# A change to a kernel

A Trainium2 kernel in Tile for eight cores. Each change is traced through the code before it is run; then its result is given, and at the end why.

## The inputs

From the reference program:

~~~python
D_MODEL = 1024
BATCH = 1
SEQ = 256
DEPTH = 1
N_ATTN_HEADS = 8
HEAD_DIM = 64
ATTN_WIDTH = N_ATTN_HEADS * HEAD_DIM
ROT_DIM = HEAD_DIM // 4
ROPE_THETA = 500000.0
MOBA_BLOCK = 256
MOBA_TOP_K = 3
Q_CHUNK = 64
SSM_WIDTH = D_MODEL // 2
SSM_GROUP = 16
N_SSM_GROUPS = SSM_WIDTH // SSM_GROUP
SSM_STATE = 64
DT_MIN = 1e-3
DT_MAX = 1e-1
D_FF = 2816
CONV_WIDTH = 3
IN_WIDTH = 3 * ATTN_WIDTH + SSM_WIDTH + 2 * D_MODEL
LN_EPS = 1e-5
DEEPNORM_ALPHA = (2.0 * DEPTH) ** 0.25
DEEPNORM_BETA = (8.0 * DEPTH) ** -0.25
NEG_INF = -1e30
kernel_name = 'moba_s5_gated_hybrid_deepnorm_block'
~~~

The reference program's inputs, by name, type and shape, before any split over the cores:

~~~text
x: bfloat16 [1, 256, 1024]
w_in: bfloat16 [1, 1024, 4096]
w_attn_proj: bfloat16 [1, 512, 1024]
ssm_a_re: bfloat16 [1, 32, 64]
ssm_a_im: bfloat16 [1, 32, 64]
ssm_log_dt: bfloat16 [1, 32]
ssm_b_re: bfloat16 [1, 32, 64, 16]
ssm_b_im: bfloat16 [1, 32, 64, 16]
ssm_c_re: bfloat16 [1, 32, 16, 64]
ssm_c_im: bfloat16 [1, 32, 16, 64]
ssm_d: bfloat16 [1, 32, 16]
w_glu: bfloat16 [1, 512, 512]
w_ssm_proj: bfloat16 [1, 512, 1024]
w_out: bfloat16 [1, 1024, 1024]
ln1_g: bfloat16 [1, 1024]
ln1_b: bfloat16 [1, 1024]
w_up: bfloat16 [1, 1024, 5632]
conv_w: bfloat16 [1, 3, 5632]
conv_b: bfloat16 [1, 5632]
w_down: bfloat16 [1, 2816, 1024]
ln2_g: bfloat16 [1, 1024]
ln2_b: bfloat16 [1, 1024]
~~~

## The kernel

This version passes the check below.

~~~python
import contextlib
import math
import ml_dtypes
import numpy as np
from concourse import bass, mybir
AX = ("core_a", "core_b", "hbm")
BF = mybir.dt.bfloat16
F32 = mybir.dt.float32
I32 = mybir.dt.int32
ACT = mybir.ActivationFunctionType
ALU = mybir.AluOpType
XAX = mybir.AxisListType.X
GROUPS = [list(range(8))]
ALPHA = 2.0 ** 0.25
EPS = 1e-5
L = 4
NCH = 256 // L
NKV = L + 1 + NCH
PIECES = [(0, 8), (8, 8), (16, 6)]
TWO_PI = 2.0 * math.pi
PI_SAFE = 3.1415925
C_COS, C_SIN = 0, 64
NCF = 128
def input_shard_spec():
    return {
        "w_attn_proj": (None, None, AX),
        "w_ssm_proj": (None, None, AX),
        "w_out": (None, None, AX),
        "w_down": (None, None, AX),
        "ssm_a_re": (None, AX, None),
        "ssm_a_im": (None, AX, None),
        "ssm_log_dt": (None, AX),
        "ssm_b_re": (None, AX, None, None),
        "ssm_b_im": (None, AX, None, None),
        "ssm_c_re": (None, AX, None, None),
        "ssm_c_im": (None, AX, None, None),
        "ssm_d": (None, AX, None),
    }
def _const_tables():
    cf = np.zeros((128, NCF), np.float32)
    inv = 500000.0 ** (-np.arange(0, 16, 2, dtype=np.float32) / np.float32(16))
    ang = np.arange(256, dtype=np.float32)[:, None] * inv[None, :].astype(np.float32)
    cs = np.concatenate([np.cos(ang), np.cos(ang)], axis=1)
    sn = np.concatenate([np.sin(ang), np.sin(ang)], axis=1)
    cf[:, C_COS:C_COS + 64] = cs.reshape(2, 128, 1, 16).repeat(2, 2).transpose(1, 0, 2, 3).reshape(128, 64)
    cf[:, C_SIN:C_SIN + 64] = sn.reshape(2, 128, 1, 16).repeat(2, 2).transpose(1, 0, 2, 3).reshape(128, 64)
    cb = np.zeros((128, 512), np.float32)
    cb[:, 0:128] = np.eye(128)
    cb[:, 128:256] = np.where(np.arange(128)[None, :] > np.arange(128)[:, None], -1e30, 0.0)
    hi = np.float32(ml_dtypes.bfloat16(ALPHA))
    cb[:, 256:384] = np.eye(128) * hi
    cb[:, 384:512] = np.eye(128) * np.float32(ml_dtypes.bfloat16(ALPHA - hi))
    return cf, cb.astype(ml_dtypes.bfloat16)
def kernel(tc, ins, outs):
    nc = tc.nc
    V, S, G, T, SP = nc.vector, nc.scalar, nc.gpsimd, nc.tensor, nc.sync
    cf_np, cb_np = _const_tables()
    cf_d = nc.inline_tensor(cf_np, name="const_f32")
    cb_d = nc.inline_tensor(cb_np, name="const_bf16")
    ENG = mybir.EngineType
    with (
        tc.manual_schedule(engines={ENG.PE, ENG.DVE, ENG.Activation, ENG.Pool, ENG.SP}),
        tc.sbuf_pool(name="sb", bufs=1) as P,
        tc.psum_pool(name="pt", bufs=2) as PT,
        tc.psum_pool(name="pm", bufs=6) as PM,
        contextlib.ExitStack() as comm,
    ):
        def sb(name, shape, dt=BF):
            return P.tile(shape, dt, name=name, tag=name)
        def ptr(name, shape):
            return PT.tile(shape, BF, name=name, tag="pt")
        def pmm(name, shape=(128, 512)):
            return PM.tile(list(shape), F32, name=name, tag="pm")
        P4 = "R (p j) f -> S (R p) j f"
        PT2 = "R p f -> S p R f"
        yg = sb("yg", [128, 2, 4, 128])
        ag = sb("ag", [128, 4, 256])
        wsg = sb("wsg", [128, 8, 8], F32)
        mg = sb("mg", [128, 2, 8, 128])
        rr = sb("rr", [128, 2, 8, 128])
        sg = sb("sg", [128, 8, 2], F32)
        ac0 = sb("ac0", [128, PIECES[0][1], 256])
        ac1, ac2 = ([sb("ac%d%d" % (t, a), [128, PIECES[t][1], 128]) for a in range(2)] for t in (1, 2))
        sg2 = sb("sg2", [128, 8, 2], F32)
        wdg = sb("wdg", [128, 8, 24], F32)
        rr2 = sb("rr2", [128, 2, 8, 128])
        gathered = [yg, ag, wsg, mg, rr, sg, ac0, *ac1, *ac2, wdg, sg2, rr2]
        def exchange(parts, behind=(), between=None):
            sent = [send(*p) for p in parts]
            for tile_ in behind:
                G.memset(tile_, 0.0)
            for n, x in enumerate(sent):
                take(x)
                if n == 0 and between is not None:
                    between()
        ones = sb("ones", [128, 512])
        V.memset(ones[:], 1.0)
        epst = sb("epst", [128, 1], F32)
        V.memset(epst[:], EPS)
        stp = sb("stp", [128, 3, NCH], F32)
        for i, v in enumerate((1.0, 4.0, 1.0)):
            V.memset(stp[:, i, :], float(L) if i == 1 else v)
        kv = sb("kv", [128, NKV], F32)
        V.tensor_tensor_scan(kv[:, 0:L + 1], stp[:, 0, 0:L + 1], stp[:, 2, 0:L + 1], -1.0, ALU.mult, ALU.add)
        V.tensor_tensor_scan(kv[:, L + 1:], stp[:, 0, :], stp[:, 1, :], -float(L), ALU.mult, ALU.add)
        warm = sb("warm", [1, 8], F32)
        xs = sb("xs", [128, 2, 1024])
        ldt = sb("ldt", [128, 2])
        are = sb("are", [128, 2])
        aim = sb("aim", [128, 2])
        bre = sb("bre", [128, 2, 2, 16])
        cri = sb("cri", [64, 2, 64])
        dsk = sb("dsk", [64, 1])
        cb = sb("cb", [128, 512])
        cf = sb("cf", [128, NCF], F32)
        SP.dma_start(out=xs[:, 0, :], in_=ins["x"][0][0:128, :])
        SP.dma_start(out=are[:], in_=ins["ssm_a_re"][0].flatten().rearrange("(t q) -> q t", q=128))
        SP.dma_start(out=xs[:, 1, :], in_=ins["x"][0][128:256, :])
        ldv = ins["ssm_log_dt"][0].rearrange("(t g) -> g t", g=2)
        S.dma_start(out=ldt[0:64, :], in_=ldv[0].partition_broadcast(64))
        S.dma_start(out=cb[:, 0:128], in_=cb_d[:, 0:128])
        S.activation(warm[:, 0:1], ones[0:1, 0:1], ACT.Exp)
        for c, nm in enumerate(("ssm_b_re", "ssm_b_im")):
            S.dma_start(out=bre[:, c], in_=ins[nm][0].rearrange("(t g) p h -> (g p) t h", g=2))
        G.dma_start(out=aim[:], in_=ins["ssm_a_im"][0].flatten().rearrange("(t q) -> q t", q=128))
        G.dma_start(out=ldt[64:128, :], in_=ldv[1].partition_broadcast(64))
        cc = comm.enter_context(tc.collective(replica_groups=GROUPS, shared_outs=[t_[:] for t_ in gathered], sems=18))
        slots = iter(cc.sems)
        def send(out, in_, pat):
            slot = next(slots)
            sizes = {"sizes": {"p": 16}} if pat is P4 else {}
            inc = cc.remote_dma_broadcast_einops(out, in_, remote_sem=slot, repeat=pat, **sizes)
            return slot, inc, out
        def take(sent):
            slot, inc, out = sent
            cc.wait_inc(slot, inc, acquire=[out])
        for c, nm in enumerate(("ssm_c_re", "ssm_c_im")):
            G.dma_start(out=cri[:, c], in_=ins[nm][0].rearrange("g h p -> (g h) p"))
        G.dma_start(out=cf[:], in_=cf_d[:, :])
        G.dma_start(out=dsk[:], in_=ins["ssm_d"][0].rearrange("g h -> (g h)").unsqueeze(1))
        G.dma_start(out=cb[:, 128:512], in_=cb_d[:, 128:512])
        kT = sb("kT", [64, L + 1, 64])
        V.memset(kT[:, 0, :], 0.0)
        wbd = sb("wbd", [128, 2, 2, L, 64])
        cpbd = sb("cpbd", [128, 2, 2, L + 1, 64])
        for w in (wbd, cpbd):
            V.memset(w[:].rearrange("p a b c d -> p (a b c d)").bitcast(F32), 0.0)
        cri2 = sb("cri2", [64, 2, 2, 64])
        G.tensor_copy(cri2[:], cri[:].unsqueeze(2).to_broadcast([64, 2, 2, 64]))
        lnb = sb("lnb", [128, 8])
        lbp = sb("lbp", [128, 8, 32])
        G.memset(lbp[:], 0.0)
        cw = sb("cw", [128, 3, 8], F32)
        V.memset(cw[:], 0.0)
        gbs = sb("gbs", [128, 2, 384])
        G.memset(gbs[:, :, 352:384], 0.0)
        gb_bc = sb("gb_bc", [128, 1024])
        wsd = sb("wsd", [128, 24], F32)
        V.memset(wsd[:], 0.0)
        ub = sb("ub", [128, 3, 2, 258])
        pid = SP.partition_id()
        w_in = ins["w_in"][0]
        wqkv = sb("wqkv", [128, 8, 3, 64])
        wu = sb("wu", [128, 8, 64])
        def load_win(dst, col, n):
            SP.dma_start(out=dst, in_=w_in[:, bass.ds(pid * n + col, n)].rearrange("(q j) n -> q j n", j=8))
        load_win(wqkv[:, :, 0, :], 0, 64)
        load_win(wqkv[:, :, 1, :], 512, 64)
        load_win(wu[:], 1536, 64)
        load_win(wqkv[:, :, 2, :], 1024, 64)
        wg = sb("wg", [128, 8, 2, 128])
        for i in range(2):
            load_win(wg[:, :, i, :], 2048 + 1024 * i, 128)
        lnc = sb("lnc", [128, 1])
        cwr = sb("cwr", [8, 352])
        rows = sb("rows", [128, 2, 128])
        SP.dma_start(out=lnc[:], in_=ins["ln1_g"][0][bass.ds(pid * 128, 128)].unsqueeze(1))
        SP.dma_start(out=lnb[:], in_=ins["ln1_b"][0].rearrange("(q j) -> q j", j=8))
        def cwv(ap):
            return ap.rearrange("k (i n) -> i k n", i=2)[:, :, bass.ds(pid * 352, 352)]
        SP.dma_start(out=cwr[0:6, :], in_=cwv(ins["conv_w"][0]))
        SP.dma_start(out=cwr[6:8, :], in_=cwv(ins["conv_b"][:, :]))
        wa = sb("wa", [128, 4, 128])
        SP.dma_start(out=wa[:], in_=ins["w_attn_proj"][0].rearrange("(q j) n -> q j n", j=4))
        wglu = sb("wglu", [128, 4, 512])
        SP.dma_start(out=wglu[:], in_=ins["w_glu"][0].rearrange("(q j) n -> q j n", j=4))
        ws = sb("ws", [128, 4, 128])
        SP.dma_start(out=ws[:], in_=ins["w_ssm_proj"][0].rearrange("(q j) n -> q j n", j=4))
        xo = sb("xo", [128, 2, 128])
        SP.dma_start(out=xo[:], in_=ins["x"][0][:, bass.ds(pid * 128, 128)].rearrange("(a p) n -> p a n", p=128))
        wout = sb("wout", [128, 8, 128])
        SP.dma_start(out=wout[:], in_=ins["w_out"][0].rearrange("(q j) n -> q j n", j=8))
        wup = sb("wup", [128, 8, 2, 352])
        def load_up(i, h, gate=G):
            rows_ = slice(2 * h, 2 * h + 2)
            if gate is not None:
                gate.memset(wup[0:1, 2 * h:2 * h + 1, i, 0:1], 0.0)
            SP.dma_start(
                out=wup[:, rows_, i, :],
                in_=ins["w_up"][0][:, bass.ds(pid * 352 + 2816 * i, 352)].rearrange("(q j) n -> q j n", j=8)[:, rows_, :],
            )
        load_up(0, 0, None)
        load_up(0, 1, None)
        wdn = [sb("wdn%d" % t, [128, J, 128]) for t, (j0, J) in enumerate(PIECES)]
        wdv = ins["w_down"][0].rearrange("(r f) n -> r f n", r=8)
        def load_wdn(t, gate=G):
            j0, J = PIECES[t]
            gate.memset(wdn[t][0:1, 0:1, 0:1], 0.0)
            SP.dma_start(out=wdn[t][:], in_=wdv[:, 16 * j0:16 * (j0 + J), :].rearrange("r (p j) n -> r p (j n)", j=J))
        ident = cb[:, 0:128]
        mask = cb[:, 128:256]
        cosv = cf[:, C_COS:C_COS + 64].rearrange("p (a i r) -> p a i r", a=2, i=2)
        sinv = cf[:, C_SIN:C_SIN + 64].rearrange("p (a i r) -> p a i r", a=2, i=2)
        pf = pmm("pf")
        def keep_clock(n):
            for _ in range(n):
                T.matmul(pf[:], lhsT=ones[:, 0:128], rhs=ones[:], start=True, stop=True)
        keep_clock(9)
        dt_t = sb("dt_t", [128, 2], F32)
        S.activation(dt_t[:], ldt[:], ACT.Exp)
        den = sb("den", [128, 4, 2], F32)
        th = sb("th", [128, 2], F32)
        ar = sb("ar", [128, 2], F32)
        V.tensor_mul(ar[:], are[:], dt_t[:])
        V.tensor_mul(th[:], aim[:], dt_t[:])
        magk = sb("magk", [128, 2, L + 1], F32)
        V.tensor_mul(magk[:], kv[:, 0:L + 1].unsqueeze(1).to_broadcast([128, 2, L + 1]), ar[:].unsqueeze(2).to_broadcast([128, 2, L + 1]))
        angt = sb("angt", [128, 2, NKV], F32)
        V.tensor_mul(angt[:], kv.unsqueeze(1).to_broadcast([128, 2, NKV]), th[:].unsqueeze(2).to_broadcast([128, 2, NKV]))
        mag = sb("mag", [128, 2, L + 1], F32)
        S.activation(mag[:], magk[:], ACT.Exp)
        S.activation(warm[:, 1:2], mag[0:1, 0, 0:1], ACT.Sin)
        d0 = sb("d0", [128, 2, 2, NCH], F32)
        for c in range(2):
            G.tensor_copy(d0[:, c], mag[:, :, L:L + 1].to_broadcast([128, 2, NCH]))
        G.memset(d0[:, :, :, 0:1], 0.0)
        qi = sb("qi", [128, 2, NKV], I32)
        V.tensor_scalar(qi[:], angt[:], 1.0 / TWO_PI, None, ALU.mult)
        V.tensor_mul(den[:, 0], are[:], are[:])
        V.tensor_mul(den[:, 1], aim[:], aim[:])
        sarg = sb("sarg", [128, 2, 2, NKV], F32)
        rr0 = sb("rr0", [128, 2, NKV], F32)
        V.scalar_tensor_tensor(rr0[:], qi[:], -TWO_PI, angt[:], ALU.mult, ALU.add)
        V.tensor_add(den[:, 2], den[:, 0], den[:, 1])
        V.tensor_scalar(sarg[:, 0], rr0[:], PI_SAFE, -PI_SAFE, ALU.min, ALU.max)
        V.reciprocal(den[:, 3], den[:, 2])
        inv = sb("inv", [128, 2, 2], F32)
        xT = sb("xT", [128, 2, 8, 128])
        xsv = xs[:].rearrange("p a (q j) -> p a j q", j=8)
        def x_transpose(a):
            ptx = ptr("pxt", [128, 8, 128])
            for j in range(8):
                T.transpose(ptx[:, j, :], xsv[:, a, j, :], ident)
            return ptx
        ptx0 = x_transpose(0)
        rr1 = sb("rr1", [128, 2, NKV], F32)
        V.scalar_tensor_tensor(rr1[:], sarg[:, 0], -1.0, sarg[:, 0], ALU.mult, ALU.max)
        V.tensor_mul(inv[:, 0], are[:], den[:, 3])
        V.tensor_scalar(sarg[:, 1], rr1[:], -1.0, math.pi / 2, ALU.mult, ALU.add)
        V.scalar_tensor_tensor(inv[:, 1], aim[:], -1.0, den[:, 3], ALU.mult, ALU.mult)
        V.tensor_copy(xT[:, 0], ptx0[:])
        ptx1 = x_transpose(1)
        sc = sb("sc", [128, 2, 2, NKV], F32)
        S.activation(sc[:], sarg[:], ACT.Sin)
        S.copy(xT[:, 1], ptx1[:])
        pct = ptr("pct", [128, 2, 64])
        for c in range(2):
            T.transpose(pct[:, c, :], cri2[:, c], cb[0:64, 0:64])
        keep_clock(2)
        xnm = sb("xnm", [128, 2], F32)
        def x_mean(a):
            for j in range(8):
                T.matmul(pf[:, a:a + 1], lhsT=xT[:, a, j, :], rhs=ones[:, 0:1], start=j == 0, stop=j == 7)
        x_mean(0)
        cTc = sb("cTc", [128, 2, 2, 16])
        for t in range(2):
            for g2 in range(2):
                g = 2 * t + g2
                S.copy(cTc[64 * g2:64 * g2 + 64, :, t, :], pct[64 * g2:64 * g2 + 64, :, 16 * g:16 * g + 16])
        S.activation(warm[:, 2:3], sc[0:1, 0, 0, 0:1], ACT.Exp)
        pw = sb("pw", [128, 2, 2, L + 1], F32)
        V.tensor_mul(pw[:, 0], mag[:], sc[:, 1, :, 0:L + 1])
        V.tensor_mul(pw[:, 1], mag[:], sc[:, 0, :, 0:L + 1])
        pwd = sb("pwd", [128, 2, 2, L], F32)
        V.tensor_sub(pwd[:], pw[:, :, :, 1:L + 1], pw[:, :, :, 0:L])
        pzz = sb("pzz", [128, 2, 2, 2, L], F32)
        for c in range(2):
            V.tensor_mul(pzz[:, c], pwd[:], inv[:, c].unsqueeze(1).unsqueeze(3).to_broadcast([128, 2, 2, L]))
        pz = sb("pz_", [128, 2, 2, L], F32)
        V.tensor_sub(pz[:, 0], pzz[:, 0, 0], pzz[:, 1, 1])
        V.tensor_add(pz[:, 1], pzz[:, 0, 1], pzz[:, 1, 0])
        w4 = sb("w4", [128, 4, 2, L, 16], F32)
        wk = sb("wk", [128, 2, 2, L, 16])
        sh = [128, 2, L, 16]
        def pb(c):
            return pz[:, c].unsqueeze(3).to_broadcast(sh)
        def bbc(c):
            return bre[:, c].unsqueeze(2).to_broadcast(sh)
        pq = pmm("pq", (128, 2, 2, 64))
        def qk_proj(a):
            for j in range(8):
                T.matmul(pq[:, a], lhsT=xT[:, a, j, :], rhs=wqkv[:, j, 0:2, :], start=j == 0, stop=j == 7)
        for a in range(2):
            qk_proj(a)
        qk = sb("qk", [128, 2, 2, 64])
        rot = sb("rot", [128, 2, 2, 2, 16], F32)
        pu = pmm("pu", (64, 256))
        for j in range(8):
            T.matmul(pu[:], lhsT=wu[:, j, :], rhs=xT[:, :, j, :], start=j == 0, stop=j == 7)
        uT = sb("uT", [128, 256])
        S.copy(qk[:, :, :, 16:64], pq[:, :, :, 16:64])
        G.tensor_mul(w4[:, 2], pb(0), bbc(1))
        V.tensor_mul(w4[:, 0], pb(0), bbc(0))
        V.tensor_mul(w4[:, 1], pb(1), bbc(1))
        V.tensor_mul(w4[:, 3], pb(1), bbc(0))
        V.tensor_sub(wk[:, :, 0], w4[:, 0], w4[:, 1])
        V.scalar_tensor_tensor(wk[:, :, 1], w4[:, 2], -1.0, w4[:, 3], ALU.mult, ALU.subtract)
        for t in range(2):
            for g2 in range(2):
                g = 2 * t + g2
                o_, i_ = wbd[64 * g2:64 * g2 + 64, t, :, :, 16 * g:16 * g + 16], wk[64 * g2:64 * g2 + 64, t]
                V.tensor_copy(o_, i_)
        S.copy(uT[0:64, :], pu[:])
        S.copy(uT[64:128, 1:256], pu[:, 0:255])
        V.tensor_mul(rot[:, 0], pq[:, :, :, 0:16], cosv)
        V.tensor_mul(rot[:, 1], pq[:, :, :, 0:16], sinv)
        V.tensor_sub(qk[:, :, :, 0:8], rot[:, 0, :, :, 0:8], rot[:, 1, :, :, 8:16])
        V.tensor_add(qk[:, :, :, 8:16], rot[:, 1, :, :, 0:8], rot[:, 0, :, :, 8:16])
        pwt = [ptr("pwt", [128, 2, 2, 128]), PM.tile([128, 2, 2, 128], BF, name="pwt1", tag="pm")]
        wT = sb("wT", [128, 2, 2, 2, 128])
        for t in range(2):
            for c in range(2):
                for m in range(L // 2):
                    T.transpose(pwt[t][:, c, m, :], wbd[:, t, c, 2 * m:2 * m + 2, :], ident)
        V.tensor_copy(wT[:, 0], pwt[0][:])
        V.tensor_copy(wT[:, 1], pwt[1][:])
        pqt = ptr("pqt", [64, 2, 256])
        for i in range(2):
            for a in range(2):
                T.transpose(pqt[:, i, a * 128:(a + 1) * 128], qk[:, a, i, :], ident)
        qkT = sb("qkT", [64, 2, 256])
        for a in range(2):
            S.copy(qkT[:, :, 128 * a:128 * a + 128], pqt[:, :, 128 * a:128 * a + 128])
        dgd = sb("dgd", [64, 64])
        G.tensor_mul(dgd[:], cb[0:64, 0:64], dsk[:, 0:1].to_broadcast([64, 64]))
        cp4 = sb("cp4", [128, 4, 2, L + 1, 16], F32)
        cpc = sb("cpc", [128, 2, 2, L + 1, 16])
        shc = [128, 2, L + 1, 16]
        for n, (c, d) in enumerate(((0, 0), (1, 1), (0, 1), (1, 0))):
            G.tensor_mul(cp4[:, n], cTc[:, c].unsqueeze(2).to_broadcast(shc), pw[:, d].unsqueeze(3).to_broadcast(shc))
        G.tensor_sub(cpc[:, 0], cp4[:, 0], cp4[:, 1])
        G.tensor_add(cpc[:, 1], cp4[:, 2], cp4[:, 3])
        for t in range(2):
            for g2 in range(2):
                g = 2 * t + g2
                G.tensor_copy(cpbd[64 * g2:64 * g2 + 64, :, t, :, 16 * g:16 * g + 16], cpc[64 * g2:64 * g2 + 64, :, t])
        dgc = sb("dgc", [128, 3, 6, 128])
        def conv_diag(E, t, k):
            M = 16 * PIECES[t][1]
            E.tensor_scalar(dgc[0:M, t, k, 0:M], cb[0:M, 0:M], cw[0:M, t, k:k + 1], None, ALU.mult)
        pe = pmm("pe", (128, 2, 2, NCH))
        uTv = uT[:].rearrange("p (j s) -> p s j", s=L)
        for c in range(2):
            for t in range(2):
                for m in range(L // 2):
                    T.matmul(pe[:, c, t, :], lhsT=wT[:, t, c, m, :], rhs=uTv[:, L - 1 - 2 * m, :], start=m == 0, stop=m == L // 2 - 1)
        pS = [pmm("pS", (128, 256)) for a in range(2)]
        T.matmul(pS[0][:, 0:128], lhsT=ident, rhs=mask, start=True, stop=False)
        T.matmul(pS[0][:, 0:128], lhsT=qkT[:, 0, 0:128], rhs=qkT[:, 1, 0:128], start=False, stop=True)
        T.matmul(pS[1][:], lhsT=qkT[:, 0, 128:256], rhs=qkT[:, 1, :], start=True, stop=False)
        T.matmul(pS[1][:, 128:256], lhsT=ident, rhs=mask, start=False, stop=True)
        cos4 = sc[:, 1, :, L + 1:].unsqueeze(1).to_broadcast([128, 2, 2, NCH])
        sin4 = sc[:, 0, :, L + 1:].unsqueeze(1).to_broadcast([128, 2, 2, NCH])
        mm1 = sb("mm1", [128, 2, 2, NCH], F32)
        mm2 = sb("mm2", [128, 2, 2, NCH], F32)
        V.tensor_mul(mm1[:], pe[:], cos4)
        mx = sb("mx", [128, 2], F32)
        nmx = sb("nmx", [128, 2], F32)
        V.reduce_max(mx[:, 0:1], pS[0][:, 0:128], XAX)
        V.reduce_max(mx[:, 1:2], pS[1][:], XAX)
        V.tensor_mul(mm2[:], pe[:], sin4)
        V.tensor_scalar(nmx[:], mx[:], -0.125, None, ALU.mult)
        ff = sb("ff", [128, 2, 2, NCH], F32)
        V.tensor_sub(ff[:, 0], mm1[:, 0], mm2[:, 1])
        V.tensor_add(ff[:, 1], mm1[:, 1], mm2[:, 0])
        gg = sb("gg", [128, 2, 2, NCH], F32)
        for c in range(2):
            V.tensor_tensor_scan(
                gg[:, c].rearrange("p b c -> p (b c)"), d0[:, c].rearrange("p b c -> p (b c)"),
                ff[:, c].rearrange("p b c -> p (b c)"), 0.0, ALU.mult, ALU.add,
            )
        pv = pmm("pv", (128, 2, 64))
        for a in range(2):
            for j in range(8):
                T.matmul(pv[:, a], lhsT=xT[:, a, j, :], rhs=wqkv[:, j, 2, :], start=j == 0, stop=j == 7)
        pcw = ptr("pcw", [128, 3, 8])
        for t, (j0, J) in enumerate(PIECES):
            M = 16 * J
            T.transpose(pcw[0:M, t, :], cwr[:, 16 * j0:16 * (j0 + J)], cb[0:8, 0:8])
        vt = sb("vt", [128, 2, 64])
        S.copy(cw[:, 0:2, :], pcw[:, 0:2, :])
        S.copy(cw[0:96, 2, :], pcw[0:96, 2, :])
        mm4 = sb("mm4", [128, 2, 2, NCH], F32)
        G.tensor_mul(mm4[:, 0], gg[:, 0], sin4[:, 0])
        for t, k in ((0, 3), (0, 4)):
            conv_diag(G, t, k)
        pg = [pmm("pg", (128, 256)) for i in range(2)]
        def gate_proj(i, j0=0, j1=8):
            for j in range(j0, j1):
                T.matmul(pg[i][:], lhsT=wg[:, j, i, :], rhs=xT[:, :, j, :], start=j == 0, stop=j == 7)
        pk = pmm("pk", (64, L, 64))
        for k in range(L):
            if k == 0:
                T.matmul(pk[:, 0, :], lhsT=dgd[:], rhs=cb[0:64, 0:64], start=True, stop=False)
            n = 0
            for t in range(2):
                for c in range(2):
                    T.matmul(pk[:, k, :], lhsT=wbd[:, t, c, k, :], rhs=cpbd[:, c, t, 0, :], start=n == 0 and k > 0, stop=n == 3)
                    n += 1
        gate_proj(0, 0, 8)
        pr = sb("pr", [128, 2, 256])
        sm = sb("sm", [128, 2], F32)
        S.activation(pr[:, 0, 0:128], pS[0][:, 0:128], ACT.Exp, bias=nmx[:, 0:1], scale=0.125, accum_out=sm[:, 0:1])
        S.activation(pr[:, 1, :], pS[1][:], ACT.Exp, bias=nmx[:, 1:2], scale=0.125, accum_out=sm[:, 1:2])
        S.copy(kT[:, 1:L + 1, :], pk[:])
        S.activation(warm[:, 3:4], sm[0:1, 1:2], ACT.Gelu_apprx_tanh)
        py = pmm("py", (128, L // 2, NCH))
        uTp = uTv[0:64].rearrange("p (m s) j -> p s m j", s=2)
        for s in range(2):
            T.matmul(py[:], lhsT=kT[:, 1 - s:3 - s, :], rhs=uTp[:, s], start=s == 0, stop=False)
        for s in range(2):
            T.matmul(py[:, 1, :], lhsT=kT[:, 3 - s:5 - s, :], rhs=uTp[:, s, 0, :], start=False, stop=False)
        gate_proj(1, 0, 1)
        mm3 = sb("mm3", [128, 2, 2, NCH], F32)
        V.tensor_mul(mm3[:, 0], gg[:, 0], cos4[:, 0])
        V.tensor_mul(mm4[:, 1], gg[:, 1], sin4[:, 1])
        V.tensor_mul(mm3[:, 1], gg[:, 1], cos4[:, 1])
        hh = sb("hh", [128, 2, 2, NCH])
        V.tensor_add(hh[:, 0], mm3[:, 0], mm4[:, 1])
        V.tensor_sub(hh[:, 1], mm3[:, 1], mm4[:, 0])
        rs = sb("rs", [128, 2], F32)
        V.reciprocal(rs[:], sm[:])
        pn = sb("pn", [128, 2, 256])
        V.tensor_scalar(pn[:, 0, 0:128], pr[:, 0, 0:128], rs[:, 0:1], None, ALU.mult)
        V.tensor_scalar(pn[:, 1, :], pr[:, 1, :], rs[:, 1:2], None, ALU.mult)
        V.tensor_copy(vt[:], pv[:])
        load_up(0, 2, V)
        wsl = sb("wsl", [128, 8], F32)
        V.reduce_sum(wsl[:], wout[:], XAX)
        for c in range(2):
            for m in range(L // 2):
                for t in range(2):
                    T.matmul(py[:, m, 1:NCH], lhsT=cpbd[:, c, t, 2 * m + 1:2 * m + 3, :], rhs=hh[:, c, t, 0:NCH - 1], start=False, stop=c == 1 and t == 1 and m == L // 2 - 1)
        yT = sb("yT", [64, 2, 128])
        yTv = yT[:].rearrange("p a (j m g) -> p a g m j", g=2, m=L // 2)
        for a in range(2):
            for g in range(2):
                S.activation(yTv[:, a, g], py[64 * g:64 * g + 64, :, 32 * a:32 * a + 32], ACT.Gelu_apprx_tanh)
        gate_proj(1, 1, 4)
        ppt = ptr("ppt", [128, 3, 128])
        T.transpose(ppt[:, 0, :], pn[:, 0, 0:128], ident)
        T.transpose(ppt[:, 1, :], pn[:, 1, 0:128], ident)
        T.transpose(ppt[:, 2, :], pn[:, 1, 128:256], ident)
        pnT = sb("pnT", [128, 3, 128])
        S.copy(pnT[:], ppt[:])
        gate_proj(1, 4, 8)
        lncf = sb("lncf", [128, 1], F32)
        V.tensor_copy(lncf[:], lnc[:])
        identf = sb("identf", [128, 128], F32)
        V.tensor_copy(identf[:], ident)
        cws = sb("cws", [128, 2, 3, 2], F32)
        V.reduce_sum(cws[:, 0], cw[:, :, 0:6].rearrange("p t (i k) -> p t i k", i=2), XAX)
        for t, k in ((0, 5), (1, 3), (1, 4)):
            conv_diag(V, t, k)
        xoc = sb("xoc", [128, 2, 128])
        V.tensor_copy(lbp[:, :, 0:1], lnb[:].unsqueeze(2))
        x_mean(1)
        pa = pmm("pa", (64, 256))
        T.matmul(pa[:, 0:128], lhsT=vt[:, 0, :], rhs=pnT[:, 0, :], start=True, stop=True)
        T.matmul(pa[:, 128:256], lhsT=vt[:, 0, :], rhs=pnT[:, 1, :], start=True, stop=False)
        T.matmul(pa[:, 128:256], lhsT=vt[:, 1, :], rhs=pnT[:, 2, :], start=False, stop=True)
        for j in range(8):
            T.matmul(pf[:, 2:3], lhsT=ones[:, 0:128], rhs=lnb[:, j:j + 1], start=j == 0, stop=j == 7)
        aT = sb("aT", [64, 256])
        S.copy(aT[:], pa[:])
        sent = [send(yg[:, a], yT[:, a, :], P4) for a in range(2)]
        sent.append(send(wsg[:], wsl[:], PT2))
        sent.append(send(ag[:], aT[:], P4))
        load_up(0, 3)
        load_up(1, 0)
        load_up(1, 1)
        for x in sent:
            take(x)
        tg = sb("tg", [128, 2, 256], F32)
        ga = sb("ga", [128, 2, 256], F32)
        S.activation(tg[:, 0], pg[0][:], ACT.Tanh, scale=0.5)
        tz = sb("tz", [128, 2, 4, 128])
        s2 = sb("s2", [128, 2, 4, 128])
        wgluv = wglu[:].rearrange("q j (m i) -> q j i m", i=4)
        pSs = pmm("pSs", (128, 2, 128))
        pA = pmm("pA", (128, 2, 128))
        m1 = sb("m1", [128, 2, 128], F32)
        m2 = sb("m2", [128, 2, 128], F32)
        mb = sb("mb", [128, 2, 128])
        def glu_mm(a, h, p=None, part=(0, 1)):
            p = p or pmm("pz", (128, 2, 128))
            for i in part:
                for j in range(4):
                    T.matmul(p[:, i, :], lhsT=wgluv[:, j, 2 * h + i, :], rhs=yg[:, a, j, :], start=j == 0, stop=j == 3)
            return p
        def glu_act(a, h, p):
            ii = slice(2 * h, 2 * h + 2)
            S.activation(tz[:, a, ii], p[:], ACT.Tanh, scale=0.5)
        def glu_mul(a, h):
            ii = slice(2 * h, 2 * h + 2)
            if a == 0:
                V.scalar_tensor_tensor(s2[:, a, ii], tz[:, a, ii], 1.0, yg[:, a, ii, :], ALU.add, ALU.mult)
            else:
                V.tensor_mul(s2[:, a, ii], tz[:, a, ii], yg[:, a, ii, :])
        def s_proj(a, js, src=None, start=False, stop=False):
            for j in js:
                m = s2[:, a, j, :] if src is None else src[:, a, j, :]
                T.matmul(pSs[:, a, :], lhsT=ws[:, j, :], rhs=m, start=start and j == js[0], stop=stop and j == js[-1])
        def a_proj(a):
            for j in range(4):
                T.matmul(pA[:, a, :], lhsT=wa[:, j, :], rhs=ag[:, j, a * 128:(a + 1) * 128], start=j == 0, stop=j == 3)
        def merge_mul(a):
            V.tensor_mul(m2[:, a], pSs[:, a, :], ga[:, 1, a * 128:(a + 1) * 128])
        def merge_add(a):
            V.tensor_add(mb[:, a, :], m2[:, a], m1[:, a])
        def attn_gate(a):
            V.tensor_mul(m1[:, a], pA[:, a, :], ga[:, 0, a * 128:(a + 1) * 128])
        pgbs = [None, None]
        def bias_up(i, js=range(8)):
            if pgbs[i] is None:
                pgbs[i] = pmm("pgb", (128, 352))
            pgb = pgbs[i]
            for j in js:
                r = 32 * (j % 4)
                T.matmul(pgb[r:r + 32, :], lhsT=lbp[:, j, :], rhs=wup[:, j, i, :], start=j < 4, stop=j >= 4, tile_position=(0, r))
            if js[-1] == 7 and i == 0:
                S.copy(gbs[:, 0, 0:352], pgb[:])
        for t, k in ((0, 0), (0, 1), (0, 2)):
            conv_diag(G, t, k)
        V.tensor_scalar(xnm[:], pf[:, 0:2], -1.0 / 1024, None, ALU.mult)
        V.tensor_scalar(ga[:, 0], tg[:, 0], 0.5, 0.5, ALU.mult, ALU.add)
        V.tensor_scalar(xoc[:, 0], xo[:, 0], xnm[:, 0:1], None, ALU.add)
        z00 = glu_mm(0, 0)
        glu_act(0, 0, z00)
        glu_mul(0, 0)
        nws = sb("nws", [128, 8], F32)
        nwm = sb("nwm", [128, 8], F32)
        V.reduce_sum(nws[:], wsg[:].rearrange("p r j -> p j r"), XAX)
        z01 = glu_mm(0, 1)
        glu_act(0, 1, z01)
        S.activation(tg[:, 1], pg[1][:], ACT.Tanh, scale=0.5)
        glu_mul(0, 1)
        V.tensor_scalar(nwm[:], nws[:], -1.0 / 1024, None, ALU.mult)
        V.tensor_scalar(ga[:, 1], tg[:, 1], 0.25, 0.25, ALU.mult, ALU.add)
        z10 = glu_mm(1, 0)
        glu_act(1, 0, z10)
        z11 = glu_mm(1, 1, part=(0,))
        wouc = sb("wouc", [128, 8, 128])
        def centre_s(js):
            for j in js:
                S.activation(wouc[:, j], wout[:, j], ACT.Identity, bias=nwm[:, j:j + 1])
        centre_s((0, 1, 2))
        for j in (6, 7):
            G.tensor_scalar(wouc[:, j], wout[:, j], nwm[:, j:j + 1], None, ALU.add)
        a_proj(0)
        s_proj(0, (0, 1, 2, 3), start=True, stop=True)
        glu_mm(1, 1, z11, (1,))
        glu_act(1, 1, z11)
        attn_gate(0)
        merge_mul(0)
        merge_add(0)
        load_up(1, 2, V)
        load_up(1, 3, V)
        glu_mul(1, 0)
        glu_mul(1, 1)
        lbm = sb("lbm", [128, 1], F32)
        V.tensor_scalar(lbm[:], pf[:, 2:3], -ALPHA / 1024, None, ALU.mult)
        centre_s((3, 4, 5))
        a_proj(1)
        attn_gate(1)
        s_proj(1, (0, 1, 2, 3), src=yg, start=True)
        s_proj(1, (0, 1, 2, 3), stop=True)
        bias_up(0)
        S.activation(xoc[:, 1], xo[:, 1], ACT.Identity, bias=xnm[:, 1:2])
        merge_mul(1)
        merge_add(1)
        sent = []
        for a in range(2):
            sent.append(send(mg[:, a], mb[:, a, :], P4))
        for x in sent:
            take(x)
        px = [pmm("px", (128, 128)) for a in range(2)]
        S.activation(warm[:, 4:5], epst[0:1, 0:1], ACT.Sqrt)
        rg = sb("rg", [128, 2, 128])
        sq = sb("sq", [128, 2, 128])
        rf = sb("rf", [128, 2, 128], F32)
        for a in range(2):
            for i in range(2):
                T.matmul(px[a][:], lhsT=xoc[:, a, :], rhs=cb[:, 256 + 128 * i:384 + 128 * i], start=i == 0, stop=False)
            for j in range(8):
                T.matmul(px[a][:], lhsT=wouc[:, j, :], rhs=mg[:, a, j, :], start=False, stop=j == 7)
            if a == 0:
                keep_clock(2)
                bias_up(1)
            if a == 1:
                S.activation(sq[:, a, :], px[a][:], ACT.Square, scale=1.0 / 32)
            V.tensor_scalar(rg[:, a, :], px[a][:], lncf[:, 0:1], None, ALU.mult)
            if a == 0:
                S.activation(sq[:, a, :], px[a][:], ACT.Square, scale=1.0 / 32)
            if a == 0:
                load_wdn(0, V)
                for t, k in ((2, 0), (2, 1), (1, 5), (2, 2), (2, 3)):
                    conv_diag(V, t, k)
                V.tensor_copy(gbs[:, 1, 0:352], pgbs[1][:])
        for a in range(2):
            S.activation(rf[:, a, :], px[a][:], ACT.Copy, scale=lncf[:, 0:1])
        order = [(t, i) for t in range(3) for i in (0, 1)]
        pups = {}
        def up_main(n, a, js=range(8)):
            t, i = order[n]
            j0, J = PIECES[t]
            M = 16 * J
            if n not in pups:
                pups[n] = pmm("pup", (128, 2, 128))
            p = pups[n]
            for j in js:
                o, r = (p[0:M], rr[:, :, j, :]) if a is None else (p[0:M, a, :], rr[:, a, j, :])
                T.matmul(o, lhsT=wup[:, j, i, 16 * j0:16 * (j0 + J)], rhs=r, start=j == 0, stop=j == 7)
        sent = [send(rr[:, 0], rg[:, 0, :], P4)]
        take(sent[0])
        up_main(0, 0)
        p1 = pmm("p1", (128, 2))
        for a in range(2):
            T.matmul(p1[:, a:a + 1], lhsT=sq[:, a, :], rhs=ones[:, 0:1], start=True, stop=True)
        st = sb("st", [128, 2], F32)
        V.tensor_copy(st[:], p1[:])
        for t, k in ((2, 4), (2, 5)):
            conv_diag(V, t, k)
        sent += [send(rr[:, 1], rg[:, 1, :], P4), send(sg[:], st[:], PT2)]
        load_wdn(1)
        load_wdn(2)
        for w in [rows[0:1, 0:1, 0:1], gb_bc[0:1, 0:1]]:
            G.memset(w, 0.0)
        for x in sent[1:]:
            take(x)
        for i, nm in enumerate(("ln1_b", "ln2_g")):
            SP.dma_start(out=rows[:, i, :], in_=ins[nm][0][bass.ds(pid * 128, 128)].partition_broadcast(128))
        SP.dma_start(out=gb_bc[:], in_=ins["ln2_b"][0].partition_broadcast(128))
        def up_evac(n, a=None):
            t, i = order[n]
            M = 16 * PIECES[t][1]
            if a is None:
                V.tensor_mul(ub[0:M, t, i, 2:258], pups[n][0:M], rstd[0:M, :])
            else:
                ta = slice(128 * a, 128 * a + 128)
                V.tensor_mul(ub[0:M, t, i, 2 + 128 * a:130 + 128 * a], pups[n][0:M, a, :], rstd[0:M, ta])
        gls = {}
        def conv_gate(t, h=slice(0, 256)):
            M = 16 * PIECES[t][1]
            if t not in gls:
                gls[t] = sb("gl%d" % t, [128, 256])
            n = h.stop - h.start
            pc = pmm("pc", (128, n))
            for k in range(3):
                T.matmul(pc[0:M], lhsT=dgc[0:M, t, 3 + k, 0:M], rhs=ub[0:M, t, 1, k + h.start:k + h.stop], start=k == 0, stop=k == 2)
            S.activation(gls[t][0:M, h], pc[0:M], ACT.Gelu_apprx_tanh, bias=cwb[0:M, t, 1:2])
        ats = {}
        cvs = {}
        def conv_tap(t):
            M = 16 * PIECES[t][1]
            cv = cvs[t] = sb("cv%d" % t, [128, 2, 256])
            S.activation(cv[0:M, 0], ub[0:M, t, 0, 2:258], ACT.Identity, bias=cwb[0:M, t, 0:1], scale=cw[0:M, t, 2:3])
        def conv_val(t, part=None):
            M = 16 * PIECES[t][1]
            cv = cvs[t]
            if part != 1:
                ats[t] = sb("at%d" % t, [128, 256])
                V.scalar_tensor_tensor(cv[0:M, 1], ub[0:M, t, 0, 1:257], cw[0:M, t, 1:2], cv[0:M, 0], ALU.mult, ALU.add)
            if part != 0:
                V.scalar_tensor_tensor(cv[0:M, 0], ub[0:M, t, 0, 0:256], cw[0:M, t, 0:1], cv[0:M, 1], ALU.mult, ALU.add)
        pvs = {}
        def conv_val_pe(t, a):
            M = 16 * PIECES[t][1]
            if t not in ats:
                ats[t] = sb("at%d" % t, [128, 256])
            pvs[t, a] = pmm("pcv", (128, 128))
            for k in range(3):
                T.matmul(pvs[t, a][0:M], lhsT=dgc[0:M, t, k, 0:M], rhs=ub[0:M, t, 0, k + 128 * a:k + 128 * a + 128], start=k == 0, stop=k == 2)
        def conv_out(t, ta=slice(0, 256)):
            M = 16 * PIECES[t][1]
            if (t, ta.start // 128) in pvs:
                V.scalar_tensor_tensor(ats[t][0:M, ta], pvs[t, ta.start // 128][0:M], cwb[0:M, t, 0:1], gls[t][0:M, ta], ALU.add, ALU.mult)
                return
            V.tensor_mul(ats[t][0:M, ta], cvs[t][0:M, 0, ta], gls[t][0:M, ta])
        wdpt = sb("wdp", [128, 22, 130])
        wdp = [wdpt[:, j0:j0 + J] for j0, J in PIECES]
        def row_sum(E, t, *js):
            for j in js:
                c = PIECES[t][0] + j
                if E is S:
                    S.activation(wdp[t][:, j, 0:128], wdn[t][:, j, :], ACT.Copy, accum_out=wsd[:, c:c + 1])
                else:
                    E.tensor_scalar(wdp[t][:, j, 0:128], wdn[t][:, j, :], 1.0, 0.0, ALU.mult, ALU.add, accum_out=wsd[:, c:c + 1])
        up_main(1, 0)
        up_main(2, 0)
        pbw = PT.tile([128, 3, 2], F32, name="pbw", tag="pt")
        for t in range(3):
            for i in range(2):
                T.matmul(pbw[:, t, i:i + 1], lhsT=gbs[:, i, 128 * t:128 * t + 128], rhs=ones[:, 0:1], start=True, stop=True)
        ph = PT.tile([128, 2], F32, name="ph", tag="pt")
        for a in range(2):
            T.matmul(ph[:, a:a + 1], lhsT=rg[:, a, :], rhs=ones[:, 0:1], start=True, stop=True)
        up_main(0, 1)
        red1 = sb("red1", [128, 2], F32)
        rstc = sb("rstc", [128, 2, 2], F32)
        V.reduce_sum(red1[:], sg[:].rearrange("p r a -> p a r"), XAX)
        S.activation(rstc[:, 0], red1[:], ACT.Sqrt, bias=epst[:, 0:1])
        row_sum(V, 0, 0, 1)
        V.reciprocal(rstc[:, 1], rstc[:, 0])
        S.activation(warm[:, 5:6], rstc[0:1, 0, 0:1], ACT.Gelu_apprx_tanh)
        cwb = sb("cwb", [128, 3, 2], F32)
        V.tensor_scalar(ub[:, :, :, 0:2], pbw[:].unsqueeze(3).to_broadcast([128, 3, 2, 2]), -1.0, None, ALU.mult)
        V.tensor_mul(cws[:, 1], cws[:, 0], pbw[:])
        V.tensor_copy(wsd[:, 22:24], ph[:])
        V.tensor_add(cwb[:], cws[:, 1], cw[:, :, 6:8])
        pbc = pmm("pbc", (128, 256))
        for a in range(2):
            T.transpose(pbc[:, a * 128:(a + 1) * 128], rstc[:, 1, a:a + 1].to_broadcast([128, 128]), identf[:])
        row_sum(V, 0, 2, 3)
        rstd = sb("rstd", [128, 256], F32)
        V.tensor_copy(rstd[:], pbc[:])
        row_sum(V, 0, 4)
        row_sum(S, 0, 5)
        up_evac(0)
        up_main(1, 1)
        tr = [sb("tr%d" % w, [128, 8, w], F32) for w in (64, 32, 16)]
        G.tensor_add(tr[0][:], wdn[1][:, :, 0:64], wdn[1][:, :, 64:128])
        G.tensor_add(tr[1][:], tr[0][:, :, 0:32], tr[0][:, :, 32:64])
        conv_tap(0)
        up_evac(1)
        up_main(2, 1)
        up_main(3, None, range(0, 4))
        up_evac(2)
        row_sum(S, 0, 6, 7)
        conv_gate(0)
        conv_val(0, 0)
        row_sum(V, 2, 3)
        conv_val(0, 1)
        conv_tap(1)
        conv_out(0)
        sent = [send(ac0[:], ats[0][:], P4)]
        G.tensor_add(tr[2][:], tr[1][:, :, 0:16], tr[1][:, :, 16:32])
        up_main(3, None, range(4, 8))
        row_sum(S, 2, 0, 1, 2)
        up_evac(3)
        up_main(4, 0)
        up_main(5, 0)
        conv_gate(1)
        up_evac(4, 0)
        row_sum(V, 2, 4, 5)
        V.reduce_sum(wsd[:, 8:16], tr[2][:], XAX)
        sent.append(send(wdg[:], wsd[:], PT2))
        up_evac(5, 0)
        conv_val(1, 0)
        up_main(4, 1)
        up_evac(4, 1)
        halves = [slice(0, 128), slice(128, 256)]
        conv_val(1, 1)
        up_main(5, 1)
        up_evac(5, 1)
        for h in halves:
            conv_out(1, h)
        conv_val_pe(2, 0)
        conv_gate(2, halves[0])
        conv_val_pe(2, 1)
        conv_gate(2, halves[1])
        sent += [send(ac1[a][:], ats[1][:, halves[a]], P4) for a in range(2)]
        G.tensor_copy(wdp[1][:, :, 0:128], wdn[1][:])
        take(sent[0])
        take(sent[1])
        wrd = sb("wrd", [128, 24], F32)
        V.reduce_sum(wrd[:], wdg[:].rearrange("p r c -> p c r"), XAX)
        V.tensor_scalar(wdpt[:, :, 128:129], wrd[:, 0:22].unsqueeze(2), -1.0 / 1024, None, ALU.mult)
        conv_out(2, halves[0])
        conv_out(2, halves[1])
        def act(t, j, a):
            return (ac1, ac2)[t - 1][a][:, j, :] if t else ac0[:, j, a * 128:(a + 1) * 128]
        pd = [pmm("pd", (128, 129)) for a in range(2)]
        def down(t, a, js=None):
            j0, J = PIECES[t]
            for j in js or range(J):
                T.matmul(pd[a][:], lhsT=act(t, j, a), rhs=wdp[t][:, j, 0:129], start=j0 + j == 0, stop=j0 + j == 21)
        prt = PT.tile([128, 2, 128], F32, name="prt", tag="pt")
        for a in range(2):
            T.transpose(prt[:, a, :], rf[:, a, :], identf[:])
        down(0, 0)
        down(0, 1)
        sent += [send(ac2[a][:], ats[2][0:96, 128 * a:128 * a + 128], P4) for a in range(2)]
        for x in sent[2:]:
            take(x)
        rsa = sb("rsa", [128, 2, 2], F32)
        V.tensor_scalar(rsa[:, 0], rstc[:, 1], ALPHA, None, ALU.mult)
        V.scalar_tensor_tensor(rsa[:, 1], wrd[:, 22:24], -1.0 / 1024, rsa[:, 0], ALU.mult, ALU.mult)
        V.tensor_scalar(rsa[:, 1], rsa[:, 1], lbm[:, 0:1], None, ALU.add)
        rowc = sb("rowc", [128, 2, 128], F32)
        ht = sb("ht", [128, 2, 128], F32)
        for a in range(2):
            V.tensor_scalar(rowc[:, a, :], rows[:, 0, :], ALPHA, rsa[:, 1, a:a + 1], ALU.mult, ALU.add)
            V.scalar_tensor_tensor(ht[:, a, :], prt[:, a, :], rsa[:, 0, a:a + 1], rowc[:, a, :], ALU.mult, ALU.add)
        S.activation(warm[:, 6:7], epst[0:1, 0:1], ACT.Sqrt)
        for t in (1, 2):
            for a in range(2):
                down(t, a)
        r2 = sb("r2", [128, 2, 128], F32)
        sq2 = sb("sq2", [128, 2, 128])
        st2 = sb("st2", [128, 2], F32)
        r2g = sb("r2g", [128, 2, 128])
        for a in range(2):
            V.scalar_tensor_tensor(r2[:, a, :], pd[a][:, 0:128], pd[a][:, 128:129], ht[:, a, :], ALU.add, ALU.add)
            V.tensor_mul(r2g[:, a, :], r2[:, a, :], rows[:, 1, :])
            S.activation(sq2[:, a, :], r2[:, a, :], ACT.Square, scale=1.0 / 32, accum_out=st2[:, a:a + 1])
        sent = [send(sg2[:], st2[:], PT2)] + [send(rr2[:, a], r2g[:, a, :], PT2) for a in range(2)]
        for x in sent:
            take(x)
        red2 = sb("red2", [128, 3, 2], F32)
        V.reduce_sum(red2[:, 0], sg2[:].rearrange("p r a -> p a r"), XAX)
        S.activation(red2[:, 1], red2[:, 0], ACT.Sqrt, bias=epst[:, 0:1])
        V.reciprocal(red2[:, 2], red2[:, 1])
        ob = sb("ob", [128, 2, 1024])
        rrf = rr2[:].rearrange("p a r f -> p a (r f)")
        def store(E, a, lo, hi):
            E.dma_start(out=outs[0][0][a * 128:(a + 1) * 128, lo:hi], in_=ob[:, a, lo:hi])
        def scale_bias(a, lo, hi):
            V.scalar_tensor_tensor(ob[:, a, lo:hi], rrf[:, a, lo:hi], red2[:, 2, a:a + 1], gb_bc[:, lo:hi], ALU.mult, ALU.add)
        def scale(a, lo, hi):
            S.activation(ob[:, a, lo:hi], rrf[:, a, lo:hi], ACT.Copy, scale=red2[:, 2, a:a + 1])
        def bias(E, a, lo, hi):
            E.tensor_add(ob[:, a, lo:hi], ob[:, a, lo:hi], gb_bc[:, lo:hi])
        scale(0, 0, 512)
        scale_bias(0, 512, 1024)
        store(SP, 0, 512, 1024)
        scale(1, 0, 256)
        bias(G, 1, 0, 256)
        bias(V, 0, 0, 512)
        store(SP, 0, 0, 512)
        scale(1, 256, 640)
        scale_bias(1, 640, 1024)
        store(SP, 1, 640, 1024)
        bias(V, 1, 256, 640)
        store(S, 1, 0, 640)
~~~

## The check

Each version is built for the chip and then run in the instruction-level simulator with its race detector on. The run must end, and the outputs must be finite and agree with the reference within bounds. A version can fail by a data race, a semaphore race, a deadlock, NaN or inf, wrong values, a read of memory that it has not written, or a refusal by the build. The simulator fills memory that was never written with NaN and refuses most reads of bytes that still belong to an earlier tile. Tile gives a tile its slot at its first write; tiles of one tag take their slots in the order in which the code first writes them, while other ready work may be reordered; a deadlock over slots is found when the kernel is built.

## Change 1, to the kernel above

~~~diff
--- before.py
+++ after.py
@@ -641,7 +641,7 @@
         V.tensor_copy(st[:], p1[:])
         for t, k in ((2, 4), (2, 5)):
             conv_diag(V, t, k)
-        sent += [send(rr[:, 1], rg[:, 1, :], P4), send(sg[:], st[:], PT2)]
+        sent += [send(sg[:], st[:], PT2), send(rr[:, 1], rg[:, 1, :], P4)]
         load_wdn(1)
         load_wdn(2)
         for w in [rows[0:1, 0:1, 0:1], gb_bc[0:1, 0:1]]:
@@ -708,6 +708,7 @@
                     E.tensor_scalar(wdp[t][:, j, 0:128], wdn[t][:, j, :], 1.0, 0.0, ALU.mult, ALU.add, accum_out=wsd[:, c:c + 1])
         up_main(1, 0)
         up_main(2, 0)
+        up_main(3, 0)
         pbw = PT.tile([128, 3, 2], F32, name="pbw", tag="pt")
         for t in range(3):
             for i in range(2):
@@ -736,15 +737,15 @@
         V.tensor_copy(rstd[:], pbc[:])
         row_sum(V, 0, 4)
         row_sum(S, 0, 5)
+        up_evac(1)
         up_evac(0)
         up_main(1, 1)
         tr = [sb("tr%d" % w, [128, 8, w], F32) for w in (64, 32, 16)]
         G.tensor_add(tr[0][:], wdn[1][:, :, 0:64], wdn[1][:, :, 64:128])
         G.tensor_add(tr[1][:], tr[0][:, :, 0:32], tr[0][:, :, 32:64])
         conv_tap(0)
-        up_evac(1)
         up_main(2, 1)
-        up_main(3, None, range(0, 4))
+        up_main(3, 1)
         up_evac(2)
         row_sum(S, 0, 6, 7)
         conv_gate(0)
@@ -755,7 +756,6 @@
         conv_out(0)
         sent = [send(ac0[:], ats[0][:], P4)]
         G.tensor_add(tr[2][:], tr[1][:, :, 0:16], tr[1][:, :, 16:32])
-        up_main(3, None, range(4, 8))
         row_sum(S, 2, 0, 1, 2)
         up_evac(3)
         up_main(4, 0)
~~~

### Trace

1. The hunks in order.
 - Hunk 1 swaps the two sends of `sent +=`: `sg` (pattern PT2) now takes its entry of `cc.sems` before `rr[:, 1]` (pattern P4).
 - Hunk 2 adds `up_main(3, 0)` after `up_main(2, 0)`. It touches a `pm` tile for `pups[3]`, `wup[:, j, 1, 128:256]` and `rr[:, 0]`.
 - Hunk 3 moves `up_evac(1)` from after `conv_tap(0)` to just before `up_evac(0)`, ahead of `up_main(1, 1)`. It also replaces `up_main(3, None, range(0, 4))` by `up_main(3, 1)`.
 - Hunk 4 removes `up_main(3, None, range(4, 8))`.

2. Hunk 1: could a wait meet the wrong increment? `send` takes `slot = next(slots)` and returns `slot, inc, out` together, and `take` waits on that same slot with its own `inc`. The swap exchanges two slots on all eight cores alike, since the program is one. `for x in sent[1:]: take(x)` still waits for both, so `rr[:, 1]` and `sg` are each acquired before use. The number of sends is unchanged against `sems=18`. Payloads are ready: `st` is copied from `p1` above, and `rg[:, 1]` was written in the earlier loop. This closes.

3. Hunk 2: are the operands present? `order` is (0,0),(0,1),(1,0),(1,1),(2,0),(2,1), so n=3 gives t=1, i=1, j0=8, M=128. The weights are `wup[:, j, 1, 128:256]`, loaded by `load_up(1, 0)` to `load_up(1, 3)`, all emitted earlier. `rr[:, 0]` was acquired by `take(sent[0])`. Operands are bf16 from SBUF and the output is fp32 in PSUM, 128 columns, which is legal.

4. Does the earlier first write of `pups[3]` exhaust the six `pm` slots? First writes run: px0, pgb1, px1, pup0, p1, pup1, pup2, pup3, pbc. By pup3, px0 and px1 have their last reads in the `rf` loop, pgb1 in the `gbs[:, 1, 0:352]` copy, and p1 in the `st` copy. The live tiles are pup0 to pup3, then pbc, five in all. After `rstd` is copied and pup0 and pup1 are evacuated, `pc` has room. No waiting cycle appears.

5. Splitting n=3 by halves: does the second group damage the first? `up_main(3, 1)` runs j=0 to 7 with `start=j == 0` into `p[0:128, 1, :]`. The Trainium skill says the first matmul's flag clears the bank's written-bits but not its data. Half 0 finished its group at j=7 with `stop`, so nothing accumulates there any more. `up_evac(3)` comes after both halves. Removing the 4-to-8 call loses no terms, because both new calls cover all eight j.

6. Hunk 3: which columns does the moved `up_evac(1)` read, and who wrote them? Called with a=None, it executes `V.tensor_mul(ub[0:M, t, i, 2:258], pups[n][0:M], rstd[0:M, :])`. For n=1, t=0, i=1 and M=128, so it reads all of `pups[1]`, shape (128, 2, 128): bytes 0 to 1023 per partition, both halves. `rstd` is ready, since its copy precedes.

7. Writers of `pups[1]` up to that point: `up_main(1, 0)` allocates it and writes `p[0:128, 0, :]`, bytes 0 to 511, for j=0 to 7. The half `p[0:128, 1, :]`, bytes 512 to 1023, is written only by `up_main(1, 1)`, which now stands two lines below, after `up_evac(0)`. Could dependency tracking place that write first? Dependencies follow code order: the read comes first, so the later matmul is a write after a read and has to wait for it. The manual schedule does not reverse this. No other line writes `pups[1]`. The half therefore still holds bytes of an earlier holder of the bank, or nothing ever written.

8. The neighbour `up_evac(0)` is different: `up_main(0, 0)` and `up_main(0, 1)` both precede it. `up_evac(2)` still follows `up_main(2, 1)`. Only n=1 breaks. Downstream, `ub[:, 0, 1, 130:258]` would feed `conv_gate(0)`, and the late result of `up_main(1, 1)` would have no reader.

9. Weighing: the sends, slots and split group hold. The moved `up_evac(1)` reads 128 columns per partition of its PSUM tile before their only writer, on every schedule. The read itself comes before any wrong value could reach an output, so the forecast is a refused read of unwritten or stale PSUM.

Verdict before the run: it reads memory that it has not written, or goes out of bounds (chance of passing: 2 in 100).

### Result

The version read memory that it had not written, or went out of bounds.

~~~text
concourse.bass_interp.WorkerFailure: Worker process crashed during simulation: 1 (exit code 1), 2 (exit code 1), 3 (exit code 1), 5 (exit code 1), 6 (exit code 1), 7 (exit code 1), 8 (exit code 1)
Worker 1 raised RuntimeError: Attempt to read data for psum tensor pup_786 (id: 33) accessed memory that's potentially conflicting with
- pf_211 (line 73, id: 1)
(The other workers' errors are in this exception's `raised`, and on stderr.)
~~~

## Trying a fix

Step 7 found it: pup_786 is likely `pups[1]`, whose half 1 `up_evac(1)` reads before `up_main(1, 1)` writes it; those bytes are still marked as those of pf_211, likely the bank's earlier holder. The read needs its writer ahead; moving that keeps the evacuation order.

~~~diff
--- before.py
+++ after.py
@@ -738,7 +738,7 @@
         row_sum(V, 0, 4)
         row_sum(S, 0, 5)
+        up_main(1, 1)
         up_evac(1)
         up_evac(0)
-        up_main(1, 1)
         tr = [sb("tr%d" % w, [128, 8, w], F32) for w in (64, 32, 16)]
         G.tensor_add(tr[0][:], wdn[1][:, :, 0:64], wdn[1][:, :, 64:128])
~~~

Both halves of `pups[1]` are written before `up_evac(1)` reads them. No TensorE line stands between the old and new place of `up_main(1, 1)`, so that engine's order is unchanged, and its operands are acquired earlier. The `pm` count stays at pup0 to pup3 plus pbc, five of six. The swapped sends and the split of n=3 have not been proved by the failed run, but both look sound, so passing is very likely. Chance of passing: 93 in 100.

The patched version passed the check.

The run confirms the cause, and the message's ids fit it: with the PSUM tiles counted in code order and `pf` as 1, tile 33 is `pups[1]`. The patch cures the fault and gives up no line of the change. Evacuating by halves, `up_evac(1, 0)` before that call and `up_evac(1, 1)` after it, would be another mend, which was not run. The swapped sends and the split n=3 passed only together, and the patched version was not run on a chip.

## Why change 1 failed

The deciding rule comes from the check: most reads of bytes that still belong to an earlier tile are refused, this `V.tensor_mul` read among them, and writing one half of a tile does not release the other. Before the change, `up_evac(1)` stood below `up_main(1, 1)`, so both halves had their writer above the read.

A chip would be harmed (not run): by the code, the half last held products of `ones`, 128.0 each. These would be scaled into `ub[:, 0, 1, 130:258]` for `conv_gate(0)`, and the result of `up_main(1, 1)` would go unread.

The trace in hindsight. Steps 6 and 7 decided it, and they hold. The result settles step 7's open alternative, "an earlier holder of the bank, or nothing ever written": the holder was `pf`. The patched version, which keeps the swapped sends, the split `up_main(3, 0)` and `up_main(3, 1)` and the evacuation of n=1 before n=0, passed the check, which agrees with steps 2, 4 and 5. Step 2 words `take` too strongly: `cc.wait_inc` holds no engine and only declares the count, and this core's later accesses of the acquired tile wait for it. Its conclusion stands.

To carry over. When a read of a tile is moved earlier, or a write of it later, check that every byte the read takes has its writer above it in the code. A tile filled by several calls, as here by two half-width ones, needs all the calls that cover the bytes read.
